# A change to a kernel

A Trainium2 kernel in raw Bass. Each change is traced through the code before it is run; then its result is given, and at the end why.

## The inputs

From the reference program:

~~~python
D_MODEL = 1024
BATCH = 1
SEQ = 512
DEPTH = 1
D_FF = 2816
FOX_HEADS = 8
FOX_HEAD_DIM = 64
FOX_WIDTH = FOX_HEADS * FOX_HEAD_DIM
Q_BLOCK = 128
GLA_HEADS = 4
GLA_DK = 64
GLA_DV = 128
GLA_KEY_WIDTH = GLA_HEADS * GLA_DK
GLA_VAL_WIDTH = GLA_HEADS * GLA_DV
GLA_GATE_RANK = 16
GLA_TAU = 16.0
GLA_CHUNK = 64
NORM_EPS = 1e-6
IN_SPLITS = [FOX_WIDTH, FOX_WIDTH, FOX_WIDTH, FOX_HEADS,
             GLA_KEY_WIDTH, GLA_KEY_WIDTH, GLA_VAL_WIDTH, GLA_GATE_RANK, GLA_VAL_WIDTH,
             D_MODEL, D_MODEL]
D_IN = sum(IN_SPLITS)
IN_OFFSETS = [sum(IN_SPLITS[:i + 1]) for i in range(len(IN_SPLITS) - 1)]
kernel_name = "hybrid_fox_gla_gated_macaron"
_drawn_inputs = setup_inputs
def setup_inputs(seed: int = 0) -> dict:
    key = jax.random.key(seed)
    ks = jax.random.split(key, 24)
    L = DEPTH
    def w(k, shape, fan_in):
        return jax.random.normal(k, shape, jnp.float32) * fan_in ** -0.5
    def gain(k, n):
        return 1.0 + 0.05 * jax.random.normal(k, (L, n), jnp.float32)
    return {
        "x": jax.random.normal(ks[0], (BATCH, SEQ, D_MODEL), jnp.float32),
        "ffn1_pre_g": gain(ks[1], D_MODEL),
        "ffn1_w_gate": w(ks[2], (L, D_MODEL, D_FF), D_MODEL),
        "ffn1_w_up": w(ks[3], (L, D_MODEL, D_FF), D_MODEL),
        "ffn1_w_down": w(ks[4], (L, D_FF, D_MODEL), D_FF),
        "ffn1_post_g": gain(ks[5], D_MODEL),
        "mix_pre_g": gain(ks[6], D_MODEL),
        "w_in": w(ks[7], (L, D_MODEL, D_IN), D_MODEL),
        "b_forget": 0.1 * jax.random.normal(ks[8], (L, FOX_HEADS), jnp.float32),
        "w_alpha_up": w(ks[9], (L, GLA_GATE_RANK, GLA_KEY_WIDTH), GLA_GATE_RANK),
        "b_alpha": 0.1 * jax.random.normal(ks[10], (L, GLA_KEY_WIDTH), jnp.float32),
        "gla_norm_g": gain(ks[11], GLA_VAL_WIDTH),
        "w_branch_fox": w(ks[12], (L, FOX_WIDTH, D_MODEL), FOX_WIDTH),
        "w_branch_gla": w(ks[13], (L, GLA_VAL_WIDTH, D_MODEL), GLA_VAL_WIDTH),
        "w_out": w(ks[14], (L, D_MODEL, D_MODEL), D_MODEL),
        "mix_post_g": gain(ks[15], D_MODEL),
        "ffn2_pre_g": gain(ks[16], D_MODEL),
        "ffn2_w_gate": w(ks[17], (L, D_MODEL, D_FF), D_MODEL),
        "ffn2_w_up": w(ks[18], (L, D_MODEL, D_FF), D_MODEL),
        "ffn2_w_down": w(ks[19], (L, D_FF, D_MODEL), D_FF),
        "ffn2_post_g": gain(ks[20], D_MODEL),
    }
def setup_inputs(seed=0):
    import zlib
    import numpy as np
    out = dict(_drawn_inputs(seed))
    spreads = {}
    factors = {'ffn2_post_g': 3.743}
    for name, (base, spread) in spreads.items():
        noise = np.random.default_rng([zlib.crc32(name.encode()), seed]).standard_normal(out[name].shape)
        drawn = base * np.exp(spread * noise) if base else spread * noise
        out[name] = __import__('jax').numpy.asarray(drawn.astype(out[name].dtype))
    for name, factor in factors.items():
        out[name] = (out[name] * factor).astype(out[name].dtype)
    return out
~~~

## The kernel

This version passes the check below. Parts that the changes do not touch are left out, as marked.

~~~python
from contextlib import ExitStack
import concourse.bass as bass
from concourse import mybir
F32 = mybir.dt.float32
F32R = mybir.dt.float32r
ACT = mybir.ActivationFunctionType
ALU = mybir.AluOpType
AX = mybir.AxisListType
P = 128
N = 512
D = 1024
FF = 2816
KD, KF, TT = D // P, FF // P, N // P
HALF = D // 2
UNIT = 1024
SLOTS = 4
EPS = 1e-6
FOX_H, FOX_D = 8, 64
GLA_H, GLA_DK, GLA_DV, CHUNK = 4, 64, 128, 64
RANK, TAU = 16, 16.0
NCH = N // CHUNK
widths = [FOX_H * FOX_D] * 3 + [FOX_H, GLA_H * GLA_DK, GLA_H * GLA_DK, GLA_H * GLA_DV, RANK, GLA_H * GLA_DV, D, D]
(C_FQ, C_FK, C_FV, C_FL, C_GQ, C_GK, C_GV, C_AL, C_GR, C_GF, C_GG) = [sum(widths[:i]) for i in range(11)]
SMALL = 48
ALR = 32
FFN_UNITS = 2 * KF + KF
U_FFN1 = 0
U_MIX = U_FFN1 + FFN_UNITS
(U_SMALL, U_FK, U_FQ, U_FV, U_GV, U_GQ, U_GK, U_GR, U_GATE, U_OUT, U_FFN2) = [
    U_MIX + x for x in (0, 1, 5, 9, 13, 17, 19, 21, 25, 49, 57)]
INPUT = U_GQ - U_MIX
FV_BANKS, GV_BANKS = (1, 2, 3, 4), (0, 5, 6, 7)
B_S, B_PT, B_OT, B_FILL, B_GLA = (1, 2), (3, 7), 0, 4, (5, 6)
U_END = U_FFN2 + FFN_UNITS
CROWS = 96 + FOX_H
MASKED = -1e30
T_Q, T_K, T_V, T_GV, T_GQ, T_GK, T_KST = 0, 4, 8, 12, 16, 18, 20
T_OG = (T_GK, T_GQ, T_GK + 1, T_GQ + 1)
T_GR = (T_Q, T_Q + 1, T_K, T_K + 1)
def slot(u):
    return u % SLOTS
def arrivals(u):
    return 16 * (u // SLOTS + 1)
A_FFN1, A_OUT, A_FFN2 = 0, KF, KF + KD
TILES = 2
PAIRS = 2
def macaron_layer(nc, x, g1pre, w1g, w1u, w1d, g1post, gmpre, w_in, b_forget, w_alpha, b_alpha,
                  gla_g, w_bf, w_bg, w_out, gmpost, g2pre, w2g, w2u, w2d, g2post, out):
    with ExitStack() as ctx:
        def sb(name, shape, dt=F32):
            return ctx.enter_context(nc.sbuf_tensor(name, shape, dt))
        def sem(name):
            return ctx.enter_context(nc.semaphore(name))
# ... lines 54 to 66 left out
        silu = scr[:, 0:1024].rearrange("p (b n) -> p b n", b=2)
        scaled = scr[:, 1024:2048]
        junk = scr[:, 2048:3072]
        normed = scr[:, 3072:5120].rearrange("p (b n) -> p b n", b=2)
        g_pre = scr[:, 5120:6144]
        g_post = scr[:, 6144:7168]
        probs = [scr[:, 0:P], scr[:, P:3 * P], scr[:, 6656:6656 + 3 * P], scr[:, 3 * P:7 * P]]
        probsT = scr[:, 1024:2048].rearrange("p (b n) -> p b n", b=2)
# ... lines 75 to 102 left out
        ve_pre = sb("ve_pre", [P, 12])
        rstd_post = sb("rstd_post", [P, 12])
        rstd_pre = sb("rstd_pre", [P, 12])
        neg_max = sb("neg_max", [P, 32])
# ... lines 107 to 109 left out
        bank = ctx.enter_context(nc.psum_tensor("bank", [P, 8, HALF], F32))
# ... lines 111 to 113 left out
        g_pre_in, g_post_in, w_al_in = sem("g_pre_in"), sem("g_post_in"), sem("w_al_in")
        second_in = [sem("second_in0"), sem("second_in1")]
        hi_ready, lo_ready, unit_used = sem("hi_ready"), sem("lo_ready"), sem("unit_used")
        a_hi_ready, a_lo_ready = sem("a_hi_ready"), sem("a_lo_ready")
        silu_ready, hidden_ready = sem("silu_ready"), sem("hidden_ready")
        y_done, post_ms, post_ve, post_rstd = sem("y_done"), sem("post_ms"), sem("post_ve"), sem("post_rstd")
        y_scaled, h_new = sem("y_scaled"), sem("h_new")
        pre_ms, pre_ve, pre_rstd = sem("pre_ms"), sem("pre_ve"), sem("pre_rstd")
        normed_ready, uT_ready, uT_hi, uT_lo = sem("normed_ready"), sem("uT_ready"), sem("uT_hi"), sem("uT_lo")
# ... lines 123 to 144 left out
        NS = len(steps)
# ... lines 146 to 150 left out
        def feature_bank(u):
            for first, banks in ((U_FK, (1, 2, 3, 4)), (U_FQ, (5, 6, 7, 0))):
                if first <= u < first + len(banks):
                    return banks[u - first]
        def y_tile(t):
            return bank[:, 2 * t:2 * t + 2, :]
        def uT_psum(t):
            return bank[:, 2 * t:2 * t + 2, :].rearrange("p b (k n) -> p (b k) n", k=KD // 2)
        def gain(g):
            return g.rearrange("(o n) -> o n", o=1).to_broadcast([P, D])
# ... lines 161 to 163 left out
        SLOTS_B = NS + 4
        FILL = {}
        for f in range(8):
            k = 0
            for n, count in enumerate((3, 3, 2) if f < 7 else (1, 1, 1, 1, 2, 2)):
                FILL[4 * f + n] = (f, range(k, k + count))
                k += count
        FILLED = {4 * f + 3 if f < 7 else 34: f for f in range(8)}
        def gbank(g):
            return bank[:, B_GLA[g % 2], :]
# ... lines 174 to 177 left out
        def kmajor(w, cols):
            return w[:, cols].rearrange("(k p) c -> p k c", p=P)
        block = ctx.enter_context(nc.Block())
        @block.sync
        def _(sp):
            def free(u, i=0):
                sp.wait_ge(lo_ready, i + (u - SLOTS + 1))
            def load(u, src, dst=None, i=0):
                free(u, i)
                dst = raw[:, slot(u), :] if dst is None else dst
                sp.dma_start(dst, src).then_inc(raw_in[slot(u)], 16)
            def tiles(u):
                return raw[:, slot(u), :].rearrange("p (k c) -> p k c", k=KD)
            def first_load(j):
                f = j // 2 * P
                sp.dma_start(tiles(j), kmajor((w1g, w1u)[j % 2], slice(f, f + P))).then_inc(raw_in[slot(j)], 16)
            def ffn_loads(u0, wg, wu, wd, peel):
                with sp.Fori(peel // 4, KF // 2) as i:
                    for j in range(4):
                        w = (wg, wu)[j % 2]
                        load(u0 + j, kmajor(w, bass.ds(i * 2 * P + (j // 2) * P, P)), tiles(u0 + j), i * 4)
                with sp.Fori(0, KF // 4) as i:
                    for j in range(4):
                        load(u0 + 2 * KF + j, wd[bass.ds(i * 4 * P + j * P, P), :], None, i * 4)
                for k in range(KF // 4 * 4, KF):
                    load(u0 + 2 * KF + k, wd[k * P:(k + 1) * P, :])
# ... lines 204 to 213 left out
            for u in range(U_FK, U_GATE):
                if u == U_FK + 3:
                    sp.wait_ge(y_scaled, TT)
                    sp.dma_start(w_al[ALR:ALR + RANK, :], w_alpha).then_inc(w_al_in, 16)
                if u in plain:
                    load(u, kmajor(w_in, slice(plain[u], plain[u] + P)), tiles(u))
                else:
                    first, col = (U_FV, C_FV) if u < U_GV else (U_GV, C_GV)
                    k = 2 * (u - first)
                    load(u, w_in[k * P:(k + 2) * P, col:col + N].rearrange("(k p) c -> p k c", p=P),
# ... lines 224 to 234 left out
            for k in range(KD):
                if k == 2:
                    free(U_OUT + k)
                    for c, arrived in ((0, raw_in[slot(U_OUT + k)]), (HALF, second_in[0])):
                        sp.dma_start(raw[:, slot(U_OUT + k), c:c + HALF],
                                     w_out[k * P:(k + 1) * P, c:c + HALF]).then_inc(arrived, 16)
                else:
                    load(U_OUT + k, w_out[k * P:(k + 1) * P, :])
            ffn_loads(U_FFN2, w2g, w2u, w2d, 0)
            for t in range(TT):
                sp.wait_ge(h_new, 8 + t + 1)
                sp.dma_start(out[t * P:(t + 1) * P, :], h[:, t, :]).then_inc(out_done, 16)
            sp.wait_ge(out_done, 16 * TT)
        @block.scalar
        def _(act):
# ... lines 250 to 255 left out
            def split(u, i=0, per=0, second=None):
                act.wait_ge(raw_in[slot(u)], i * (16 * per // SLOTS) + arrivals(u))
                if second is not None:
                    act.wait_ge(*second)
                if not isinstance(i, int) or u + per * i >= SLOTS:
                    act.wait_ge(unit_used, i * per + (u - SLOTS + 1))
                nc.scalar.activation(w_hi[:, slot(u), :], raw[:, slot(u), :], ACT.Copy).then_inc(hi_ready, 1)
            def split_a(u, tile):
                nc.scalar.activation(a_hi[:, slot(u), :], tile, ACT.Copy).then_inc(a_hi_ready, 1)
            squared = []
            def junk_free(mine, count):
                for last in squared:
                    act.wait_ge(*last)
                squared[:] = [(mine, count)]
            def pre_sq(q, t):
                if q < TT:
                    act.wait_ge(x_in[t], 16)
                else:
                    act.wait_ge(h_new, q - TT + 1)
                junk_free(pre_ms, q + 1)
                nc.scalar.activation(junk, h[:, t, :], ACT.Square, scale=D ** -0.5,
                                     accum_out=ms_pre[:, q:q + 1]).then_inc(pre_ms, 1)
            def post_sq(r, t, half):
                if t < TT - 1:
                    act.wait_ge(y_done, (TT - 1) * (r // TT) + t + 1)
                else:
                    act.wait_ge(unit_used, (U_MIX, U_FFN2, U_END)[r // TT])
                junk_free(post_ms, r + 1)
                nc.scalar.activation(junk, y_tile(t), ACT.Square, scale=(2 if half else 1) * D ** -0.5,
                                     accum_out=ms_post[:, r:r + 1]).then_inc(post_ms, 1)
            def uT_evac(q, t):
                act.wait_ge(uT_ready, q + 1)
                nc.scalar.activation(u_hi[:, :, t * P:(t + 1) * P], uT_psum(t), ACT.Copy).then_inc(uT_hi, 1)
            def boundary(b, u_next, small_next=False):
                r, q, half = TT * (b - 1), TT * b, b != 2
                if b == 3:
                    for t in range(TT):
                        post_sq(r + t, t, half)
                    return
                for t in range(2):
                    post_sq(r + t, t, half)
                    pre_sq(q + t, t)
                post_sq(r + 2, 2, half)
                uT_evac(q, 0)
                split(u_next, second=(second_in[0], 16) if small_next else None)
                uT_evac(q + 1, 1)
                post_sq(r + 3, 3, half)
                split(u_next + 1)
                pre_sq(q + 2, 2)
                split(u_next + 2)
                split(u_next + 3)
                pre_sq(q + 3, 3)
                uT_evac(q + 2, 2)
                uT_evac(q + 3, 3)
            def ffn(u0, layer, a0):
                def pair(i, down):
                    for j in range(4):
                        if j % 2 == 0:
                            act.wait_ge(unit_used, i * 4 + (u0 + j + 1))
                            nc.scalar.activation(silu[:, j // 2, :], bank[:, j, :], ACT.Silu).then_inc(silu_ready, 1)
                        split(u0 + j + 4, i, 4)
                        if down:
                            split_a(u0 + j + 4, arena[:, j, :])
# ... lines 319 to 329 left out
                    split(ud + k)
                    act.wait_ge(hidden_ready, PAIRS + layer * KF + k + 1)
                    split_a(ud + k, arena[:, k, :])
            pre_sq(0, 0)
            pre_sq(1, 1)
            uT_evac(0, 0)
            split(0)
            uT_evac(1, 1)
            pre_sq(2, 2)
            split(1)
            pre_sq(3, 3)
            split(2)
            split(3)
            uT_evac(2, 2)
            uT_evac(3, 3)
            ffn(U_FFN1, 0, A_FFN1)
            boundary(1, U_MIX, small_next=True)
            act.wait_ge(const_in, 16 * len(consts_dma))
            for s in range(INPUT):
                v = U_MIX + s
                act.wait_ge(unit_used, v + 1)
                if s == 0:
                    nc.scalar.activation(small[0:SMALL, :], bank[0:SMALL, 0, :], ACT.Identity,
                                         bias=bias_small[:, :]).then_inc(evac, 1)
                elif v in plain:
                    tile = T_K + v - U_FK if v < U_FQ else T_Q + v - U_FQ
                    nc.scalar.activation(arena[:, tile, :], bank[:, feature_bank(v), :], ACT.Copy,
                                         scale=1.0 if v < U_FQ else FOX_D ** -0.5).then_inc(evac, 1)
                elif v in (U_FV + 3, U_GV + 3):
                    for t in range(TT):
                        tile, banks = (T_V, FV_BANKS) if v < U_GV else (T_GV, GV_BANKS)
                        nc.scalar.activation(arena[:, tile + t, :], bank[:, banks[t], :],
                                             ACT.Copy).then_inc(evac, 1)
                if s == 1:
                    act.wait_ge(evac, 1)
                    nc.scalar.activation(fsum[0:FOX_H, :], small[0:FOX_H, :], ACT.Abs).then_inc(f_act, 1)
                    act.wait_ge(f_act, 1)
                    nc.scalar.activation(fsum[0:FOX_H, :], fsum[0:FOX_H, :], ACT.Exp, scale=-1.0).then_inc(f_act, 1)
                    act.wait_ge(f_act, 2)
                    nc.scalar.activation(fsum[0:FOX_H, :], fsum[0:FOX_H, :], ACT.Ln, bias=1.0).then_inc(f_act, 1)
                if s == 3:
                    for j in range(2):
                        act.wait_ge(z_ready, j + 1)
                        nc.scalar.activation(ga[:, j, :], bank[:, 6 + j, :], ACT.Identity,
                                             bias=bias_alpha[:, j:j + 1]).then_inc(z_out, 1)
                if s == 4:
                    act.wait_ge(z_out, 2)
                    nc.scalar.activation(gb, ga, ACT.Abs).then_inc(a_act, 1)
                    act.wait_ge(a_act, 1)
                    nc.scalar.activation(gb, gb, ACT.Exp, scale=-1.0).then_inc(a_act, 1)
                    act.wait_ge(a_act, 2)
                    nc.scalar.activation(gb, gb, ACT.Ln, bias=1.0).then_inc(a_act, 1)
                if s == 5:
                    act.wait_ge(a_dve, 2)
                    nc.scalar.activation(ga, gb, ACT.Exp, scale=1.0 / TAU).then_inc(a_act, 1)
                if s == 6:
                    act.wait_ge(a_dve, 3)
                    kst = arena[:, T_KST:T_KST + 2, :]
                    nc.scalar.activation(kst, kst, ACT.Exp, scale=1.0 / TAU).then_inc(a_act, 1)
                split(v + 4)
            for sl in range(SLOTS_B):
                if sl in FILLED:
                    f = FILLED[sl]
                    v = U_GQ + f
                    tile, scale = ((T_GQ + f, GLA_DK ** -0.5) if v < U_GK else (T_GK + v - U_GK, 1.0) if v < U_GR
                                   else (T_GR[v - U_GR], 1.0))
                    act.wait_ge(unit_used, v + 1)
                    if v >= U_GR:
                        act.wait_ge(scores_ready, 16)
                    nc.scalar.activation(arena[:, tile, :], bank[:, B_FILL, :], ACT.Copy, scale=scale).then_inc(evac, 1)
                if sl < NS:
                    hh, qb = steps[sl]
                    kend = (qb + 1) * P
                    act.wait_ge(max_ready, sl + 1)
                    if sl >= TT:
                        act.wait_ge(pt_ready, sl - TT + 1)
                    nc.scalar.activation(probs[qb], bank[:, B_S[sl % 2], 0:kend], ACT.Exp,
                                         bias=neg_max[:, sl:sl + 1],
                                         accum_out=rowsum[:, sl:sl + 1]).then_inc(exp_done, 1)
                if 2 <= sl < NS + 2:
                    s = sl - 2
                    kend = (steps[s][1] + 1) * P
                    act.wait_ge(pt_ready, s + 1)
                    if s >= 2:
                        act.wait_ge(pv_done, s - 1)
                    nc.scalar.activation(probsT[:, s % 2, 0:kend], bank[:, B_PT[s % 2], 0:kend],
                                         ACT.Copy).then_inc(pt_copied, 1)
                if sl >= 10 and (sl - 10) % 8 == 0:
                    p = (sl - 10) // 8
                    act.wait_ge(pv_done, 8 * p + 8)
                    nc.scalar.activation(of_hi[:, p, :], bank[:, B_OT, :], ACT.Copy).then_inc(fox_hi, 1)
                if sl == 9:
                    act.wait_ge(a_dve, 5)
                    nc.scalar.activation(ga, gb, ACT.Exp, scale=-1.0 / TAU).then_inc(a_act, 1)
                if sl in FILLED:
                    if v >= U_GR:
                        act.wait_ge(evac, 18 + f)
                        if v > U_GR:
                            act.wait_ge(gr_ready, v - U_GR)
                        nc.scalar.activation(gr_exp, arena[:, tile, :], ACT.Exp, scale=-1.0).then_inc(gr_e, 1)
                    split(v + 4, second=(second_in[0], 32) if v + 4 == U_GATE + 2 else None)
                for g in gla_slots.get(sl, ()):
                    kind, n = gla_steps[g]
                    if kind == "kst" and n == 1:
                        act.wait_ge(kst_ready, 2)
                        for i in range(2):
                            nc.scalar.activation(kst_tok[:, 2 * i:2 * i + 2, :].rearrange("p t f -> p (t f)"),
                                                 gbank(i), ACT.Copy).then_inc(kst_copied, 1)
                    if kind == "attn":
                        act.wait_ge(attn_ready, n + 1)
                        act.wait_ge(intra_zeroed, 1)
                        if n >= 2:
                            act.wait_ge(o_ready, n - 1)
                        src = gbank(g).rearrange("p (t c) -> p t c", t=TT)
                        for c in range(2):
                            rows = slice(c * CHUNK, (c + 1) * CHUNK)
                            nc.scalar.activation(intra[rows, n % 2, :, rows], src[rows, :, rows], ACT.Copy).then_inc(attn_copied, 1)
                    if kind == "o":
                        act.wait_ge(o_ready, n + 1)
                        nc.scalar.activation(msq[:, n, :], gbank(g), ACT.Square).then_inc(sq_ready, 1)
                    if kind == "ms":
                        act.wait_ge(gms_ready, n + 1)
                        nc.scalar.activation(msq[:, n, :], gbank(g), ACT.Copy).then_inc(ms_out, 1)
                if sl == NS + 2:
                    act.wait_ge(ms_out, GLA_H)
                    nc.scalar.activation(msq, msq, ACT.Ln, bias=eps_t[:, :]).then_inc(gla_act, 1)
                    act.wait_ge(gla_act, 1)
                    nc.scalar.activation(msq, msq, ACT.Exp, scale=-0.5).then_inc(gla_act, 1)
            for n in range(GLA_H):
                act.wait_ge(og_ready, n + 1)
                nc.scalar.activation(og_hi[:, n, :], arena[:, T_OG[n], :], ACT.Copy).then_inc(og_hi_ready, 1)
            act.wait_ge(pv_done, NS)
            def four_tiles(i, last):
                for m in range(4):
                    for j in range(3):
                        v = U_GATE + 3 * m + j
                        if j < 2:
                            act.wait_ge(unit_used, i * 12 + (v + 1))
                            nc.scalar.activation(sig[:, 2 * (m % 2) + j, :], bank[:, 4 * ((m + 1) % 2) + j, :],
                                                 ACT.Sigmoid).then_inc(gate_sig, 1)
                        elif last and m == 3:
                            act.wait_ge(fox_used, KD)
                            for k in range(4):
                                act.wait_ge(merged, TILES + k + 1)
                                split_a(U_OUT + k, arena[:, k, :])
                        k = 3 * m + j + 4
                        mm = k // 3
                        second = (second_in[mm % 2], i * 32 + 16 * (mm // 2 + 1 + (mm + 1) % 2)) if k % 3 == 2 else None
                        split(v + 4, i, 12, second)
            with act.Fori(0, KD // 4 - 1) as i:
                four_tiles(i, False)
            four_tiles(KD // 4 - 1, True)
            act.wait_ge(merged, TILES + KD)
            for k in range(4, KD):
                split(U_OUT + k)
                split_a(U_OUT + k, arena[:, k, :])
            boundary(2, U_FFN2)
            ffn(U_FFN2, 1, A_FFN2)
            boundary(3, None)
        @block.vector
        def _(dve):
            V = nc.vector
            def split(u, i=0, per=0):
                dve.wait_ge(hi_ready, i * per + (u + 1))
                V.tensor_tensor(w_lo[:, slot(u), :], raw[:, slot(u), :], w_hi[:, slot(u), :].bitcast(F32),
                                ALU.subtract).then_inc(lo_ready, 1)
            def split_a(a, u, tile, i=0):
                dve.wait_ge(a_hi_ready, i * 4 + (a + 1))
                V.tensor_tensor(a_lo[:, slot(u), :], tile, a_hi[:, slot(u), :].bitcast(F32),
                                ALU.subtract).then_inc(a_lo_ready, 1)
            def norm_in(q, t):
                dve.wait_ge(pre_rstd, q + 1)
                if t == 0:
                    dve.wait_ge(g_pre_in, 16 * (q // TT + 1))
                if q >= TT:
                    dve.wait_ge(h_new, q - TT + 1)
                if q >= 2:
                    dve.wait_ge(uT_ready, q - 1)
                V.scalar_tensor_tensor(normed[:, q % 2, :], h[:, t, :], rstd_pre[:, q:q + 1], g_pre,
                                       ALU.mult, ALU.mult).then_inc(normed_ready, 1)
            def uT_rest(q, t):
                dve.wait_ge(uT_hi, q + 1)
                cols = slice(t * P, (t + 1) * P)
                V.tensor_tensor(u_lo[:, :, cols], uT_psum(t), u_hi[:, :, cols].bitcast(F32),
                                ALU.subtract).then_inc(uT_lo, 1)
            def residual(r, t):
                dve.wait_ge(post_rstd, r + 1)
                if t == 0:
                    dve.wait_ge(g_post_in, 16 * (r // TT + 1))
                if r >= 1:
                    dve.wait_ge(h_new, r)
                V.scalar_tensor_tensor(scaled, y_tile(t), rstd_post[:, r:r + 1],
                                       g_post.rearrange("p (b n) -> p b n", b=2), ALU.mult, ALU.mult).then_inc(y_scaled, 1)
                dve.wait_ge(y_scaled, r + 1)
                V.tensor_tensor(h[:, t, :], h[:, t, :], scaled, ALU.add).then_inc(h_new, 1)
            def boundary(b, u_next):
                r, q = TT * (b - 1), TT * b
                if b == 3:
                    for t in range(TT):
                        residual(r + t, t)
                    return
                for t in range(2):
                    residual(r + t, t)
                    norm_in(q + t, t)
                uT_rest(q, 0)
                split(u_next)
                uT_rest(q + 1, 1)
                residual(r + 2, 2)
                split(u_next + 1)
                norm_in(q + 2, 2)
                residual(r + 3, 3)
                dve.wait_ge(lo_ready, u_next + 3)
                split(u_next + 3)
                norm_in(q + 3, 3)
                uT_rest(q + 2, 2)
                uT_rest(q + 3, 3)
            def ffn(u0, layer, a0):
                def pair(i, down):
                    for j in range(4):
                        if j % 2:
                            dve.wait_ge(unit_used, i * 4 + (u0 + j + 1))
                            dve.wait_ge(silu_ready, i * 2 + (layer * KF + j // 2 + 1))
                            f = (bass.ds(i * 2 + j // 2, 1))
                            V.tensor_tensor(arena[:, f, :], silu[:, j // 2, :].rearrange("p (o n) -> p o n", o=1),
                                            bank[:, j:j + 1, :], ALU.mult).then_inc(hidden_ready, 1)
                        split(u0 + j + 4, i, 4)
                        if down:
                            split_a(a0 + j, u0 + j + 4, arena[:, j, :])
                with dve.Fori(0, KF // 2 - 1) as i:
                    pair(i, False)
                dve.wait_ge(hidden_ready, PAIRS + layer * KF + 4)
                pair(KF // 2 - 1, True)
                ud = u0 + 2 * KF
                with dve.Fori(0, 4) as i:
                    for j in range(4):
                        split(ud + j + 4, i, 4)
                        dve.wait_ge(hidden_ready, i * 4 + (PAIRS + layer * KF + j + 5))
                        split_a(a0 + j + 4, ud + j + 4, arena[:, bass.ds(i * 4 + (j + 4), 1), :].rearrange("p o n -> p (o n)"), i)
                for k in (20, 21):
                    split(ud + k)
                    dve.wait_ge(hidden_ready, PAIRS + layer * KF + k + 1)
                    split_a(a0 + k, ud + k, arena[:, k, :])
            V.memset(bias_small[:, :], 0.0).then_inc(bias_set, 1)
            V.memset(ones[:, :], 1.0)
            V.memset(eps_t[:, :], EPS).then_inc(merged, TILES)
            V.memset(c_parts[:, :].bitcast(F32), 0.0)
            V.memset(mean_g[:, :], 1.0 / GLA_DV).then_inc(hidden_ready, PAIRS)
            dve.wait_ge(const_step, 10)
            V.tensor_copy(ident_r[:, :], ident[:, :])
            V.tensor_copy(causal[:, :], arena[:, 0, 0:P])
            V.tensor_copy(head_sel[:, :, :].rearrange("p h o -> p (h o)"), arena[0:CROWS, 1, 0:2 * FOX_H]).then_inc(consts, 1)
            norm_in(0, 0)
            norm_in(1, 1)
            uT_rest(0, 0)
            split(0)
            uT_rest(1, 1)
            norm_in(2, 2)
            split(1)
            norm_in(3, 3)
            split(2)
            split(3)
            uT_rest(2, 2)
            uT_rest(3, 3)
            ffn(U_FFN1, 0, A_FFN1)
            boundary(1, U_MIX)
            for s in range(INPUT):
                v = U_MIX + s
                if s == 1:
                    dve.wait_ge(f_act, 3)
                    V.scalar_tensor_tensor(fsum[0:FOX_H, :], small[0:FOX_H, :], 0.0, fsum[0:FOX_H, :],
                                           ALU.min, ALU.subtract).then_inc(f_dve, 1)
                    dve.wait_ge(f_dve, 1)
                    V.tensor_tensor_scan(cum[0:FOX_H, :], ones[0:FOX_H, 0:1].to_broadcast([FOX_H, N]), fsum[0:FOX_H, :],
                                         0.0, ALU.mult, ALU.add).then_inc(f_dve, 1)
                    dve.wait_ge(f_dve, 2)
                    for r in (0, 64):
                        last = V.tensor_copy(c_parts[r:r + FOX_H, :], cum[0:FOX_H, :])
                    last.then_inc(f_dve, 1)
                    dve.wait_ge(f_dve, 3)
                    for r in (32, 96):
                        last = V.tensor_tensor(c_parts[r:r + FOX_H, :], cum[0:FOX_H, :], c_parts[0:FOX_H, :].bitcast(F32),
                                               ALU.subtract)
                    last.then_inc(f_dve, 1)
                    dve.wait_ge(f_dve, 4)
                    V.tensor_scalar(c_neg[:, :], c_parts[:, :].bitcast(F32), -1.0, None, ALU.mult).then_inc(c_ready, 1)
                if s == 4:
                    dve.wait_ge(a_act, 3)
                    V.scalar_tensor_tensor(ga, ga, 0.0, gb, ALU.min, ALU.subtract).then_inc(a_dve, 1)
                    dve.wait_ge(a_dve, 1)
                    for j in range(2):
                        for n in range(NCH):
                            cols = slice(n * CHUNK, (n + 1) * CHUNK)
                            last = V.tensor_tensor_scan(gb[:, j, cols], ones[:, 0:1].to_broadcast([P, CHUNK]), ga[:, j, cols],
                                                        0.0, ALU.mult, ALU.add)
                    last.then_inc(a_dve, 1)
                if s == 5:
                    dve.wait_ge(a_dve, 2)
                    for j in range(2):
                        bj = gb[:, j, :].rearrange("p (n c) -> p n c", n=NCH)
                        last = V.tensor_tensor(arena[:, T_KST + j, :].rearrange("p (n c) -> p n c", n=NCH),
                                               bj[:, :, CHUNK - 1:CHUNK].to_broadcast([P, NCH, CHUNK]), bj, ALU.subtract)
                    last.then_inc(a_dve, 1)
                    dve.wait_ge(a_act, 4)
                    ends = ga.rearrange("p j (n c) -> p j n c", n=NCH)[:, :, :, CHUNK - 1]
                    V.tensor_copy(decay[:, :, :], ends).then_inc(a_dve, 1)
                split(v + 4)
            for sl in range(SLOTS_B):
                if sl < NS:
                    kend = (steps[sl][1] + 1) * P
                    dve.wait_ge(scores_ready, sl + 1)
                    V.tensor_reduce(neg_max[:, sl:sl + 1], bank[:, B_S[sl % 2], 0:kend], AX.X, ALU.max,
                                    negate=True).then_inc(max_ready, 1)
                if 1 <= sl <= NS:
                    s = sl - 1
                    dve.wait_ge(exp_done, s + 1)
                    V.reciprocal(rinv[:, s:s + 1], rowsum[:, s:s + 1]).then_inc(rinv_ready, 1)
                    dve.wait_ge(rinv_ready, s + 1)
                    V.tensor_scalar(probs[steps[s][1]], probs[steps[s][1]], rinv[:, s:s + 1], None,
                                    ALU.mult).then_inc(probs_ready, 1)
                for g in gla_slots.get(sl - 1, ()):
                    kind, n = gla_steps[g]
                    if kind == "kv" and n % 2:
                        j = n // 2
                        dve.wait_ge(kv_ready, n + 1)
                        if j:
                            dve.wait_ge(o_ready, 2)
                        for c in range(NCH - 1):
                            kv = gbank(g - 1 + c % 2)[:, (c // 2) * GLA_DV:(c // 2 + 1) * GLA_DV]
                            if c == 0:
                                V.tensor_copy(state[:, 1, :], kv).then_inc(state_ready, 1)
                            else:
                                dve.wait_ge(state_ready, j * (NCH - 1) + c)
                                V.scalar_tensor_tensor(state[:, c + 1, :], state[:, c, :], decay[:, j, c:c + 1],
                                                       kv, ALU.mult, ALU.add).then_inc(state_ready, 1)
                if sl >= 10 and (sl - 10) % 8 == 0:
                    p = (sl - 10) // 8
                    dve.wait_ge(fox_hi, p + 1)
                    V.tensor_tensor(of_lo[:, p, :], bank[:, B_OT, :], of_hi[:, p, :].bitcast(F32),
                                    ALU.subtract).then_inc(fox_lo, 1)
                if sl == 8:
                    dve.wait_ge(evac, 19)
                    qin = arena[:, T_GQ:T_GQ + 2, :]
                    V.tensor_tensor(qin, qin, ga, ALU.mult).then_inc(a_dve, 1)
                if sl == 16:
                    dve.wait_ge(evac, 21)
                    dve.wait_ge(a_act, 6)
                    kin, kst = arena[:, T_GK:T_GK + 2, :], arena[:, T_KST:T_KST + 2, :]
                    V.tensor_tensor(kst, kst, kin, ALU.mult).then_inc(a_dve, 1)
                    V.tensor_tensor(kin, kin, ga, ALU.mult).then_inc(a_dve, 1)
                if sl in FILLED:
                    split(U_GQ + FILLED[sl] + 4)
                if sl - 1 in FILLED and FILLED[sl - 1] >= 4:
                    n = FILLED[sl - 1] - 4
                    dve.wait_ge(gr_e, n + 1)
                    V.tensor_scalar(gr_exp, gr_exp, 1.0, None, ALU.add).then_inc(gr_step, 1)
                    dve.wait_ge(gr_step, 2 * n + 1)
                    V.reciprocal(gr_exp, gr_exp).then_inc(gr_step, 1)
                    dve.wait_ge(gr_step, 2 * n + 2)
                    gr = arena[:, T_GR[n], :]
                    V.tensor_tensor(gr, gr, gr_exp, ALU.mult).then_inc(gr_ready, 1)
                if sl in gated_slots:
                    n = gated_slots[sl]
                    dve.wait_ge(gr_ready, n + 1)
                    dve.wait_ge(on_ready, n + 1)
                    tile = arena[:, T_OG[n], :]
                    V.tensor_tensor(tile, tile, arena[:, T_GR[n], :], ALU.mult).then_inc(og_raw, 1)
                for g in gla_slots.get(sl, ()):
                    kind, n = gla_steps[g]
                    if kind == "o":
                        dve.wait_ge(sq_ready, n + 1)
                        V.tensor_scalar(arena[:, T_OG[n], :], gbank(g), gn[:, n:n + 1], None, ALU.mult).then_inc(on_ready, 1)
            for n in range(GLA_H + 1):
                if n < GLA_H:
                    tile = arena[:, T_OG[n], :]
                    dve.wait_ge(og_raw, n + 1)
                    dve.wait_ge(gla_act, 2)
                    V.tensor_tensor(tile, tile, msq[:, n, :], ALU.mult).then_inc(og_ready, 1)
                if n:
                    dve.wait_ge(og_hi_ready, n)
                    V.tensor_tensor(og_lo[:, n - 1, :], arena[:, T_OG[n - 1], :], og_hi[:, n - 1, :].bitcast(F32),
                                    ALU.subtract).then_inc(og_lo_ready, 1)
            def four_tiles(i, last):
                for m in range(4):
# ... lines 713 to 721 left out
                    dve.wait_ge(gate_sig, i * 8 + (2 * m + 2))
                    dve.wait_ge(unit_used, i * 12 + (v + 3))
                    V.tensor_tensor(part[:, s0:s0 + 2, :], sig[:, s0:s0 + 2, :], bank[:, b0 + 2:b0 + 4, :],
                                    ALU.mult).then_inc(gate_mul, 1)
                    dve.wait_ge(gate_mul, i * 4 + (m + 1))
                    V.tensor_tensor(arena[:, bass.ds(i * 4 + m, 1), :], part[:, s0:s0 + 1, :], part[:, s0 + 1:s0 + 2, :],
                                    ALU.add).then_inc(merged, 1)
                    split(v + 6, i, 12)
            with dve.Fori(0, KD // 4 - 1) as i:
# ... lines 731 to 733 left out
            for k in range(4, KD):
                split(U_OUT + k)
                split_a(A_OUT + k, U_OUT + k, arena[:, k, :])
            boundary(2, U_FFN2)
            ffn(U_FFN2, 1, A_FFN2)
            boundary(3, None)
        @block.tensor
        def _(pe):
            mm = nc.tensor.matmul
            def weights(u, i=0, per=0):
                pe.wait_ge(lo_ready, i * per + (u + 1))
            def feature_product(u, dst, k_tiles=range(KD), rhs_hi=u_hi, rhs_lo=u_lo, k0=0, k1=KD - 1):
                for k in k_tiles:
                    w = slice(k * P, (k + 1) * P)
                    mm(dst, w_hi[:, slot(u), w], rhs_hi[:, k - k0, :], start=k == k0, stop=False)
                    mm(dst, w_hi[:, slot(u), w], rhs_lo[:, k - k0, :], start=False, stop=False)
                    last = mm(dst, w_lo[:, slot(u), w], rhs_hi[:, k - k0, :], start=False, stop=k == k1)
                return last
            def token_product(u, t, first, final):
                s, toks = slot(u), slice(t * P, (t + 1) * P)
                for a, w in ((a_hi, w_hi), (a_hi, w_lo), (a_lo, w_hi)):
                    for c in range(2):
                        last = mm(bank[:, 2 * t + c, :], a[:, s, toks], w[:, s, c * HALF:(c + 1) * HALF],
                                  start=first and a is a_hi and w is w_hi, stop=final and a is a_lo)
                return last
            def transposes(q, t):
                pe.wait_ge(normed_ready, q + 1)
                for k in range(KD):
                    last = nc.tensor.transpose(bank[:, 2 * t + k // 4, (k % 4) * P:(k % 4 + 1) * P],
                                               normed[:, q % 2, k * P:(k + 1) * P], ident[:, :])
                last.then_inc(uT_ready, 1)
            def last_units(b, u0, a0):
                q = TT * b
                for t in range(TT):
                    for k in range(4):
# ... lines 769 to 772 left out
                        if t == TT - 1:
                            last.then_inc(unit_used, 1)
                            if k == 1 and b < 3:
                                transposes(q + 1, 1)
                    if t < TT - 1:
                        last.then_inc(y_done, 1)
                    if b < 3 and t == 2:
                        transposes(q, 0)
            def first_units(b, u0, small_first=False):
                q = TT * b
                def part(j, t0, t1, final=False):
                    toks, s = slice(t0 * P, t1 * P), slot(u0 + j)
                    m = SMALL if small_first and j == 0 else P
                    if t0 == 0:
                        weights(u0 + j)
# ... lines 788 to 793 left out
                    if final:
                        last.then_inc(unit_used, 1)
                pe.wait_ge(uT_lo, q + 2)
                part(0, 0, 2)
# ... lines 798 to 805 left out
            def ffn(u0, layer, a0, b):
                first_units(b - 1, u0)
                with pe.Fori(1, KF // 2) as i:
                    for j in range(4):
                        if j % 2 == 0:
                            pe.wait_ge(hidden_ready, i * 2 + (layer * KF + j // 2 + 1))
                        weights(u0 + j, i, 4)
                        feature_product(u0 + j, bank[:, j, :]).then_inc(unit_used, 1)
                ud = u0 + 2 * KF
                def down(k, i=0, first=False):
                    weights(ud + k, i, 4)
                    pe.wait_ge(a_lo_ready, i * 4 + (a0 + k + 1))
                    for n, t in enumerate((0, 2, 3, 1)):
                        if first and t < 2:
                            pe.wait_ge(hidden_ready, PAIRS + layer * KF + KF - 1 + t)
                        last = token_product(ud + k, t, first, False)
                    last.then_inc(unit_used, 1)
                for k in range(4):
                    down(k, first=k == 0)
# ... lines 825 to 833 left out
            ffn(U_FFN1, 0, A_FFN1, 1)
            first_units(1, U_MIX, small_first=True)
            pe.wait_ge(evac, 1)
            pe.wait_ge(w_al_in, 16)
# ... lines 838 to 841 left out
            for s in range(4, INPUT):
                v = U_MIX + s
                weights(v)
                if v in bank_evac:
# ... lines 846 to 848 left out
                if v in plain:
                    last = feature_product(v, bank[:, feature_bank(v), :])
                else:
                    first, banks = (U_FV, FV_BANKS) if v < U_GV else (U_GV, GV_BANKS)
                    for kk in range(2):
                        k = 2 * (v - first) + kk
                        w = slice(kk * HALF, (kk + 1) * HALF)
                        for t in range(TT):
# ... lines 857 to 860 left out
                            last = mm(dst, u_lo[:, k, toks], w_hi[:, slot(v), w], start=False, stop=k == KD - 1)
                last.then_inc(unit_used, 1)
            pe.wait_ge(evac, 13)
            pe.wait_ge(c_ready, 1)
# ... lines 865 to 867 left out
            for sl in range(SLOTS_B):
# ... lines 869 to 880 left out
                if sl in FILL:
                    f, k_tiles = FILL[sl]
                    if k_tiles[0] == 0:
                        weights(U_GQ + f)
                        pe.wait_ge(evac, INPUT + f if f else 13)
                    last = feature_product(U_GQ + f, bank[:, B_FILL, :], k_tiles)
                    if k_tiles[-1] == KD - 1:
                        last.then_inc(unit_used, 1)
                for g in gla_slots.get(sl, ()):
                    kind, n = gla_steps[g]
# ... lines 891 to 963 left out
            with pe.Fori(0, KD // 4) as i:
                for m in range(4):
# ... lines 966 to 969 left out
                    for j in range(2):
                        weights(v + j, i, 12)
                        feature_product(v + j, bank[:, b0 + j, :]).then_inc(unit_used, 1)
                    weights(v + 2, i, 12)
                    pe.wait_ge(fox_lo, FOX_H // 2)
                    feature_product(v + 2, bank[:, b0 + 2, :], range(4), of_hi, of_lo, 0, 3).then_inc(fox_used, 1)
                    pe.wait_ge(og_lo_ready, GLA_H)
                    feature_product(v + 2, bank[:, b0 + 3, :], range(4, 8), og_hi, og_lo, 4, 7).then_inc(unit_used, 1)
            for k in range(4):
                weights(U_OUT + k)
                pe.wait_ge(a_lo_ready, A_OUT + k + 1)
                for t in (2, 3, 0, 1):
                    if k == 0:
                        pe.wait_ge(merged, TILES + (KD - 1 if t >= 2 else KD))
                    last = token_product(U_OUT + k, t, k == 0, False)
                last.then_inc(unit_used, 1)
            last_units(2, U_OUT + 4, A_OUT + 4)
            ffn(U_FFN2, 1, A_FFN2, 3)
        @block.gpsimd
        def _(pool):
            G = nc.gpsimd
            G.dma_start(g_pre, gain(g1pre)).then_inc(g_pre_in, 16)
            G.dma_start(g_post, gain(g1post)).then_inc(g_post_in, 16)
            G.memset(half_neg[:, :], -0.5).then_inc(const_step, 1)
            G.memset(ident[:, :], 0.0).then_inc(const_step, 1)
# ... lines 995 to 1008 left out
            def rsqrt(arrived, n, ms, ve, rstd, stepped, ready, eps):
                pool.wait_ge(arrived, n + 1)
                c = slice(n, n + 1)
                G.tensor_scalar(ve[:, c], ms[:, c], eps, None, ALU.add).then_inc(stepped, 1)
                pool.wait_ge(stepped, n + 1)
                G.tensor_tensor(rstd[:, c], ve[:, c], half_neg[:, :], ALU.pow).then_inc(ready, 1)
            def pre(n):
                rsqrt(pre_ms, n, ms_pre, ve_pre, rstd_pre, pre_ve, pre_rstd, EPS)
            def post(n, half):
                rsqrt(post_ms, n, ms_post, ve_post, rstd_post, post_ve, post_rstd, 4 * EPS if half else EPS)
            def between(b, half, u_next):
                for t in range(TT):
                    post(TT * b + t, half)
                    if t != 2:
                        if t == 3:
                            pre(TT * (b + 1) + 2)
                            u = u_next + 2
                            pool.wait_ge(hi_ready, u + 1)
                            pool.wait_ge(lo_ready, u)
                            G.tensor_tensor(w_lo[:, slot(u), :], raw[:, slot(u), :], w_hi[:, slot(u), :].bitcast(F32),
                                            ALU.subtract).then_inc(lo_ready, 1)
                        pre(TT * (b + 1) + t)
# ... lines 1031 to 1033 left out
            G.dma_start(g_pre, gain(gmpre)).then_inc(g_pre_in, 16)
            between(0, True, U_MIX)
            pool.wait_ge(c_ready, 1)
            G.memset(scr[:, 2048:3072], 0.0).then_inc(intra_zeroed, 1)
# ... lines 1038 to 1046 left out
            G.dma_start(g_pre, gain(g2pre)).then_inc(g_pre_in, 16)
            G.dma_start(g_post, gain(gmpost)).then_inc(g_post_in, 16)
            between(1, False, U_FFN2)
            pool.wait_ge(y_scaled, 2 * TT)
            G.dma_start(g_post, gain(g2post)).then_inc(g_post_in, 16)
            for t in range(TT):
                post(2 * TT + t, True)
_INS = ["x", "ffn1_pre_g", "ffn1_w_gate", "ffn1_w_up", "ffn1_w_down", "ffn1_post_g", "mix_pre_g", "w_in",
        "b_forget", "w_alpha_up", "b_alpha", "gla_norm_g", "w_branch_fox", "w_branch_gla", "w_out",
        "mix_post_g", "ffn2_pre_g", "ffn2_w_gate", "ffn2_w_up", "ffn2_w_down", "ffn2_post_g"]
def kernel(**inputs):
# ... lines 1058 to 1062 left out
    for name in _INS:
        a = np.ascontiguousarray(inputs[name])[0]
        arrays[f"in_{name}"] = a
        args.append(nc.dram_tensor(f"in_{name}", a.shape, mybir.dt.from_np(a.dtype), kind="ExternalInput").ap())
    out = nc.dram_tensor("out", (N, D), F32, kind="ExternalOutput").ap()
# ... lines 1068 to 1071 left out
~~~

## The check

Each version is built for the chip and then run in the instruction-level simulator with its race detector on. The run must end, and the outputs must be finite and agree with the reference within bounds. A version can fail by a data race, a semaphore race, a deadlock, NaN or inf, wrong values, a read of memory that it has not written, or a refusal by the build. The simulator fills memory that was never written with NaN and refuses most reads of bytes that still belong to an earlier tile.

## Change 1, to the kernel above

~~~diff
--- before.py
+++ after.py
@@ -512,16 +512,19 @@
                 cols = slice(t * P, (t + 1) * P)
                 V.tensor_tensor(u_lo[:, :, cols], uT_psum(t), u_hi[:, :, cols].bitcast(F32),
                                 ALU.subtract).then_inc(uT_lo, 1)
-            def residual(r, t):
-                dve.wait_ge(post_rstd, r + 1)
+            def with_gain(r, t):
+                dve.wait_ge(post_ms, r + 1)
                 if t == 0:
                     dve.wait_ge(g_post_in, 16 * (r // TT + 1))
                 if r >= 1:
                     dve.wait_ge(h_new, r)
-                V.scalar_tensor_tensor(scaled, y_tile(t), rstd_post[:, r:r + 1],
-                                       g_post.rearrange("p (b n) -> p b n", b=2), ALU.mult, ALU.mult).then_inc(y_scaled, 1)
+                V.tensor_tensor(scaled, y_tile(t), g_post.rearrange("p (b n) -> p b n", b=2), ALU.mult).then_inc(y_scaled, 1)
+            def residual(r, t):
+                with_gain(r, t)
                 dve.wait_ge(y_scaled, r + 1)
-                V.tensor_tensor(h[:, t, :], h[:, t, :], scaled, ALU.add).then_inc(h_new, 1)
+                dve.wait_ge(post_rstd, r + 1)
+                V.scalar_tensor_tensor(h[:, t, :], scaled, rstd_post[:, r:r + 1], h[:, t, :],
+                                       ALU.mult, ALU.add).then_inc(h_new, 1)
             def boundary(b, u_next):
                 r, q = TT * (b - 1), TT * b
                 if b == 3:
~~~

### Trace

1. Diff, in order.
 - New `with_gain(r, t)`: its first wait becomes `post_ms` >= r+1 instead of `post_rstd`. The `g_post_in` and `h_new` waits stay. It writes `scaled` (scr 1024:2048) as `y_tile(t)` times `g_post` with `tensor_tensor`, and increments `y_scaled`.
 - New `residual(r, t)`: it calls `with_gain`, waits `y_scaled` >= r+1 and `post_rstd` >= r+1, then writes `h[:, t, :]` as `scaled * rstd_post[:, r:r+1] + h` and increments `h_new`.

2. Is the PSUM read ordered after PE's writes and apart from ScalarE's read? For r=0, t=0, ScalarE waits `y_done` >= 1, runs `nc.scalar.activation(junk, y_tile(t), ACT.Square, ...)` on banks 0 and 1, and increments `post_ms` to 1 at completion. The new DVE wait is exactly 1. For r=3, ScalarE first waits `unit_used` >= U_MIX, then makes `post_ms` 4; DVE waits 4 and reads banks 6 and 7. For r=6 (boundary 2, t=2) the wait is 7, and for r=11 it is 12. Only `post_sq` increments `post_ms`, once per r in order, so no other increment can meet the wait. The square has finished on the same banks before DVE starts.

3. Can a later write to the banks come too early? Bank reading ends with the instruction that increments `y_scaled`, as before. `normed_ready` for the next transposes follows `norm_in`, which waits `h_new` >= q-TT+1. `h_new` follows `y_scaled` on the DVE. The inner waits of `last_units` and `first_units` are partly left out; either semaphore still comes after the bank read.

4. Is `scaled` overwritten while still being read? For r=1, `dve.wait_ge(h_new, r)` waits 1, the completion of the h update for r=0 that reads `scaled`. For r=5 it waits 5, for r=11 it waits 11. Within one tile, the second instruction waits `y_scaled` >= r+1 before reading, which covers the same-engine read-after-write that the Trainium skill's Vector engine page says needs a semaphore. `junk` is 2048:3072 and `silu` is 0:1024, so both are disjoint from `scaled`. `probsT` shares its columns, but at boundary 2 `post_ms` >= 5 follows ScalarE's `act.wait_ge(pv_done, NS)`, earlier in that queue.

5. Is `rstd_post` written before use? Pool's `rsqrt` waits `post_ms` >= n+1, writes `ve_post`, waits `post_ve`, writes the column and increments `post_rstd`. The moved wait stands directly before the instruction that reads column r. Columns 0 to 11 fit the [P, 12] tile.

6. Does anything use `y_scaled` as a sign that `post_rstd` was reached? Pool waits `y_scaled` >= 2*TT = 8 before reloading `g_post`. All eight reads of `g_post` now belong to the instructions that make `y_scaled` 8, so the DMA cannot overtake a reader. SP waits `y_scaled` >= 4 before filling `w_al`. Its allocation is left out; the `g_post` and bank reads are finished at that point, and the `scaled` read was already later than that signal in the old code.

7. Could there be a cycle? `post_rstd` r+1 needs `post_ms` r+1 and Pool's queue. In `between`, Pool reaches `post(1)` after `pre(TT)`, which needs `pre_ms`, hence `h_new` >= 1; that comes from `residual(0)`, which needs only `post(0)`. Before t=3, Pool's order is post(2), post(3), then pre. Each `post` is placed before work that depends on its residual. The third `g_post` load needs `y_scaled` 8, produced by boundaries 1 and 2 alone. Counts and order of increments are unchanged.

8. Are the operands legal? `tensor_tensor` takes one PSUM input and one SBUF input; the PSUM page allows one PSUM tensor input per Vector instruction. Both inputs are [P, 2, 512]; the output is [P, 1024] fp32 in SBUF. The old instruction and `activation(junk, y_tile(t), ...)` had the same split of shapes, but other `tensor_tensor` calls keep output rank equal to input rank, for example through `"p (o n) -> p o n"`. Whether the builder insists on that for this opcode is not printed; element counts agree at 1024. The second instruction has `scaled`, `h` and output all [P, 1024], a [P, 1] scalar, all starting at partition 0. In place on `h` it reads and writes each element at the same index.

9. Are the values right? Old: h + (y·rstd)·g. New: h + (y·g)·rstd. Only fp32 rounding moves, and both operators are right: mult by the scalar, then add of `h`. The `half` scaling stays in the square's scale and `4 * EPS`. The 3.743 factor on `ffn2_post_g` is carried once.

10. Weighing: no race, cycle or value fault follows. The riskiest new access is the earlier PSUM read of `y_tile(t)`, closed by `dve.wait_ge(post_ms, r + 1)`; the moved scalar read is closed by `dve.wait_ge(post_rstd, r + 1)`. The remaining doubt is a rank check by the builder on `tensor_tensor`. The forecast is a pass.

Verdict before the run: it passes the check (chance of passing: 88 in 100).

### Result

The version passed the check.

## Why change 1 passed

A near version failed with a data race:

~~~text
PsumBankConflict: PSUM bank conflict (core 0): DVE READ(bank) and the earlier Activation READ(bank) both use PSUM bank 0, partitions 0-31, and nothing orders them: the earlier instruction is Activation instruction #122 and engine DVE is only synchronized with Activation instructions through #121.
Prior Instruction I-610 : ACT Activation wait:S[pre_ms]>=4 out=[dt.float32@scr_set+2048:[[7168, 128], [1, 1024]], dt.float32@ms_post_set:[[12, 128], [1, 1]]] in=[dt.float32@bank_set:[[4096, 128], [1, 1024]], 0, 0.0625, 0] func=ActivationFunctionType.Square  update:S[post_ms]++1
[cut]
~~~

From that version to this one:

~~~diff
--- before.py
+++ after.py
@@ -514,8 +514,5 @@
                                 ALU.subtract).then_inc(uT_lo, 1)
             def with_gain(r, t):
-                if t < TT - 1:
-                    dve.wait_ge(y_done, (TT - 1) * (r // TT) + t + 1)
-                else:
-                    dve.wait_ge(unit_used, (U_MIX, U_FFN2, U_END)[r // TT])
+                dve.wait_ge(post_ms, r + 1)
                 if t == 0:
                     dve.wait_ge(g_post_in, 16 * (r // TT + 1))
~~~

The place that could break most easily is the PSUM read in `with_gain`, which now comes before `post_rstd`. ScalarE reads the same banks in `nc.scalar.activation(junk, y_tile(t), ACT.Square, ...)`. Both engines read the result of the same PE work, so PE's signal alone would not keep them apart. The line that does is `dve.wait_ge(post_ms, r + 1)`: the square increments `post_ms` when it completes, so DVE starts on the banks after ScalarE has left them. In the original kernel `dve.wait_ge(post_rstd, r + 1)` gave the same order through Pool, whose `rsqrt` waits on `post_ms`.

The near version waited on `y_done` for t below 3 and on `unit_used` for t = 3. These are the signals that release ScalarE's own square. Its run reports a DVE read and an Activation read of bank 0; the Activation instruction is the Square that updates `post_ms`, and DVE was synchronized only through the Activation instruction before it. The rule comes from the message, and the Trainium skill's PSUM page agrees: two engines on one bank and quadrant at once collide, reads against reads included.

The later `dve.wait_ge(post_rstd, r + 1)` protects the moved scalar operand, and `dve.wait_ge(h_new, r)` protects the reuse of `scaled`.

On a chip. No chip run of this version is shown, and a pass in the simulator leaves that open.

The trace in hindsight. The forecast was right. Step 2 decided it: `post_ms` reaches r+1 only after the square on the same banks, with 1, 4, 7 and 12 correct for r = 0, 3, 6 and 11. Step 6 is right that "the `scaled` read was already later than that signal in the old code", since the old add also read `scaled` after `y_scaled`. It does not say outright that `y_scaled` 4 no longer implies `post_rstd` 4; no printed waiter on `y_scaled` needs that. Step 3 leaned partly on left-out lines of `last_units` and `first_units`, and step 6 on the allocation of `w_al`. The result settles step 8's doubt: the build accepts the [P, 1024] output with [P, 2, 512] inputs.

To carry over. When a Vector read of PSUM is moved ahead of a wait on a derived statistic, check that the wait left in front of it still follows the other engine's read of the same bank, since a signal from the PE writer alone does not order two readers.
